# A change to a kernel

A Trainium2 kernel in raw Bass. Each change is traced through the code before it is run; then its result is given, and at the end why.

## The inputs

From the reference program:

~~~python
D_MODEL = 1024
BATCH = 1
SEQ = 512
DEPTH = 2
CHUNK = 64
N_META = 16
N_A_LAYERS = DEPTH // 2
N_B_LAYERS = DEPTH - N_A_LAYERS
S5_GROUP = 16
S5_GROUPS = D_MODEL // S5_GROUP
S5_STATE = 64
S5_MIN_STEP = 1e-3
S5_MAX_STEP = 1e-1
N_HEADS = 16
N_KV_HEADS = 4
HEAD_DIM = 64
GQ = N_HEADS // N_KV_HEADS
WINDOW = 128
WINDOW_CHUNKS = WINDOW // CHUNK
FFN_DIM = 2816
CONV_WIDTH = 3
RMS_EPS = 1e-6
NEG_INF = -1e30
kernel_name = 'yoco_s5_swa_sink_convffn_meta'
_drawn_inputs = setup_inputs
def setup_inputs(seed: int = 0) -> dict:
    key = jax.random.key(seed)
    ks = jax.random.split(key, 24)
    nrm = jax.random.normal
    f32 = jnp.float32
    D, F, G, P, Hc = D_MODEL, FFN_DIM, S5_GROUPS, S5_STATE, S5_GROUP
    qd, kvd = N_HEADS * HEAD_DIM, 2 * N_KV_HEADS * HEAD_DIM
    n_idx = jnp.arange(P, dtype=f32)
    return {
        'x': nrm(ks[0], (BATCH, SEQ, D), f32),
        'meta': nrm(ks[1], (N_META, D), f32),
        's5_norm': 1.0 + 0.02 * nrm(ks[2], (N_A_LAYERS, D), f32),
        's5_lambda_re': -0.5 + 0.01 * nrm(ks[3], (N_A_LAYERS, G, P), f32),
        's5_lambda_im': math.pi * n_idx + 0.01 * nrm(ks[4], (N_A_LAYERS, G, P), f32),
        's5_log_step': jax.random.uniform(ks[5], (N_A_LAYERS, G), f32, math.log(S5_MIN_STEP), math.log(S5_MAX_STEP)),
        's5_b_re': nrm(ks[6], (N_A_LAYERS, G, P, Hc), f32) * (2 * Hc) ** -0.5,
        's5_b_im': nrm(ks[7], (N_A_LAYERS, G, P, Hc), f32) * (2 * Hc) ** -0.5,
        's5_c_re': nrm(ks[8], (N_A_LAYERS, G, Hc, P), f32) * (2 * P) ** -0.5,
        's5_c_im': nrm(ks[9], (N_A_LAYERS, G, Hc, P), f32) * (2 * P) ** -0.5,
        's5_d': nrm(ks[10], (N_A_LAYERS, D), f32),
        's5_w_glu': nrm(ks[11], (N_A_LAYERS, D, 2 * D), f32) * D ** -0.5,
        'kv_norm': 1.0 + 0.02 * nrm(ks[12], (D,), f32),
        'w_kv': nrm(ks[13], (D, kvd), f32) * D ** -0.5,
        'attn_norm': 1.0 + 0.02 * nrm(ks[14], (N_B_LAYERS, D), f32),
        'w_q': nrm(ks[15], (N_B_LAYERS, D, qd), f32) * D ** -0.5,
        'sinks': 0.5 * nrm(ks[16], (N_B_LAYERS, N_HEADS), f32),
        'w_o': nrm(ks[17], (N_B_LAYERS, qd, D), f32) * qd ** -0.5,
        'ffn_norm': 1.0 + 0.02 * nrm(ks[18], (DEPTH, D), f32),
        'ffn_w_up': nrm(ks[19], (DEPTH, D, 2 * F), f32) * D ** -0.5,
        'ffn_conv': nrm(ks[20], (DEPTH, CONV_WIDTH, 2 * F), f32) * CONV_WIDTH ** -0.5,
        'ffn_w_down': nrm(ks[21], (DEPTH, F, D), f32) * F ** -0.5,
        'final_norm': 1.0 + 0.02 * nrm(ks[22], (D,), f32),
    }
def setup_inputs(seed=0):
    import zlib
    import numpy as np
    out = dict(_drawn_inputs(seed))
    spreads = {}
    factors = {'s5_norm': 5.671,
     's5_lambda_re': 8.0,
     's5_b_re': 2.898,
     's5_b_im': 2.92,
     's5_c_re': 2.888,
     's5_c_im': 2.876,
     'kv_norm': 8.0,
     'attn_norm': 8.0,
     'sinks': 4.288,
     'ffn_norm': 2.784,
     'final_norm': 2.825}
    for name, (base, spread) in spreads.items():
        noise = np.random.default_rng([zlib.crc32(name.encode()), seed]).standard_normal(out[name].shape)
        drawn = base * np.exp(spread * noise) if base else spread * noise
        out[name] = __import__('jax').numpy.asarray(drawn.astype(out[name].dtype))
    for name, factor in factors.items():
        out[name] = (out[name] * factor).astype(out[name].dtype)
    return out
~~~

## The kernel

This version passes the check below. Parts that the changes do not touch are left out, as marked.

~~~python
from contextlib import ExitStack
import numpy as np
import concourse.bass as bass
from concourse import mybir
F32 = mybir.dt.float32
F32R = mybir.dt.float32r
I32 = mybir.dt.int32
ACT = mybir.ActivationFunctionType
ALU = mybir.AluOpType
AX = mybir.AxisListType
P = 128
D = 1024
SEQ = 512
META = 16
L = SEQ + META
HALF = L // 2
KD = D // P
FFN = 2816
KF = FFN // P
EPS = 1e-6
G, S, HC = 64, 64, 16
T = 8
NC = L // T
# ... lines 24 to 37 left out
LIVE = (META - (CONV - 1)) // 4 * 4
MID = META + SEQ // 2
ALL_TOKENS = ((0, HALF), (HALF, L))
LIVE_TOKENS = ((LIVE, (LIVE + L) // 2), ((LIVE + L) // 2, L))
Q_LEAD = META - LIVE
Q_TOKENS = ((LIVE, MID), (MID - Q_LEAD, L))
# ... lines 44 to 49 left out
KC = KD // 2
# ... lines 51 to 61 left out
class Chain:
    def __init__(self, eng, sem):
        self.eng, self.sem, self.base, self.moving, self.k = eng, sem, 0, None, 0
    def did(self, ins):
        self.k += 1
        ins.then_inc(self.sem, 1)
# ... lines 68 to 71 left out
    def wait(self, value):
        self.eng.wait_ge(self.sem, value)
    def sync(self):
        self.eng.wait_ge(self.sem, self.value())
    def link(self, ins):
        self.did(ins)
        self.sync()
    def loop(self, i, per):
        self.base, self.k = self.base + self.k - per, 0
# ... lines 81 to 83 left out
        self.base, self.k, self.moving = self.base + per * (n + 1), 0, None
def trunk(nc, x, meta, s5_norm, s5_lambda_re, s5_lambda_im, s5_log_step, s5_b_re, s5_b_im, s5_c_re, s5_c_im,
          s5_d, s5_w_glu, kv_norm, w_kv, attn_norm, w_q, sinks, w_o, ffn_norm, ffn_w_up, ffn_conv, ffn_w_down,
          final_norm, out, k_scratch, v_scratch):
    first = (nc.sbuf_base + 31) // 32 * 8
# ... lines 89 to 92 left out
    class Zone:
        def __init__(self, col, cols):
            self.col, self.end = col, col + cols
        def put(self, name, cols, dtype=F32):
            assert self.col + cols <= self.end, (name, self.col + cols - self.end)
            t = at(name, self.col, cols, dtype)
            self.col += (cols + 7) // 8 * 8
            return t
# ... lines 101 to 106 left out
    Z_B = Z_A + 2 * KD * L
    Z_C = Z_B + 2 * KF * L
    C_COLS = last - first - Z_C
# ... lines 110 to 128 left out
    tiles = lambda t, n: t[:].rearrange("p (k n) -> p k n", k=n)
    za = Zone(Z_A, 2 * KD * L)
    xa_hi = tiles(za.put("xa_hi", KD * L, F32R), KD)
    xa_lo = tiles(za.put("xa_lo", KD * L, F32R), KD)
    zb = Zone(Z_B, 2 * KF * L)
    act_hi = tiles(zb.put("act_hi", KF * L, F32R), KF)
    act_lo = tiles(zb.put("act_lo", KF * L, F32R), KF)
# ... lines 136 to 140 left out
    za = Zone(Z_A, 2 * KD * L)
    xc = za.put("xc", T * D)
    za = Zone(Z_A, 2 * KD * L)
    zb = Zone(Z_B, 2 * KF * L)
# ... lines 145 to 156 left out
    zc = Zone(Z_C, C_COLS)
    phase = zc.put("phase", PAIRS * 2 * NV)[:].rearrange("p (q r c) -> p q r c", q=PAIRS, r=2)
    zrot = zc.put("zrot", 2 * 8 * NV)[:].rearrange("p (b q r c) -> p b q r c", b=2, q=4, r=2)
    gy = zc.put("gy", 2 * T * P)[:].rearrange("p (b t c) -> p b t c", b=2, t=T)
    lpow = [zc.put(f"lpow{r}", PAIRS * (T + 1))[:].rearrange("p (k q) -> p k q", k=T + 1) for r in range(2)]
    coef = [zc.put(f"coef{r}", PAIRS) for r in range(2)]
    rho = zc.put("rho", PAIRS)
    ph = [zc.put(f"ph{n}", 2 * PAIRS)[:].rearrange("p (r q) -> p r q", r=2) for n in range(2)]
    gain5 = zc.put("gain5", G)
    ssq5 = zc.put("ssq5", T)
    rst5 = zc.put("rst5", T)
    zp = Zone(Z_C, 2 * PAIRS * NC)
# ... lines 169 to 179 left out
    zh = Zone(Z_H, KD * L)
    win_t = zh.put("win_t", 2 * 2 * 4 * TH)[:].rearrange("p (b r q t h) -> p b r q t h", b=2, r=2, q=4, t=T)
    win = zh.put("win", 2 * 2 * 4 * P)[:].rearrange("p (b r q s) -> p b r q s", b=2, r=2, q=4)
    zr = Zone(Z_RAW, W_RAW)
# ... lines 184 to 188 left out
    zs = Zone(Z_SPL, W_SPL)
    braw = [zs.put(f"braw{r}", PAIRS * HC)[:].rearrange("p (q h) -> p q h", q=PAIRS) for r in range(2)]
    craw = [zs.put(f"craw{r}", KD * 2 * S)[:].rearrange("p (r t s) -> p r t s", r=KD, t=2) for r in range(2)]
    zs = Zone(Z_SPL, W_SPL)
    kern = zs.put("kern", 2 * 8 * TH)[:].rearrange("p (b q c) -> p b q c", b=2, q=8)
    zs = Zone(Z_SPL + 4 * TH * 7, W_SPL - 4 * TH * 7)
    bpad = [zs.put(f"bpad{r}", PAIRS * 2 * HC)[:].rearrange("p (q g h) -> p q g h", q=PAIRS, g=2) for r in range(2)]
    zc = Zone(Z_C, C_COLS)
    rinv = zc.put("rinv", L)
# ... lines 198 to 210 stand in the diff
    rden = tiles(zc.put("rden", 2 * NQ), 2)
    dint = zc.put("dint", KEYS * NQ, I32)
    zb = Zone(Z_B, 2 * KF * L)
    xq_hi = tiles(zb.put("xq_hi", KD * L, F32R), KD)
    xq_lo = tiles(zb.put("xq_lo", KD * L, F32R), KD)
    ao_hi = tiles(zb.put("ao_hi", KD * L, F32R), KD)
    ao_lo = tiles(zb.put("ao_lo", KD * L, F32R), KD)
    kvt = tiles(zb.put("kvt", 4 * L), 4)
    vtok = zb.put("vtok", 5 * 2 * P)[:].rearrange("p (n c) -> p n c", n=5)
    za = Zone(Z_A, 2 * KD * L)
# ... lines 221 to 227 left out
    za = Zone(Z_A, 2 * KD * L)
# ... lines 229 to 232 left out
    kv_v = w_kv.rearrange("(k p) c -> p k c", p=P)
    q_v = w_q[0].rearrange("(k p) c -> p k c", p=P)
    o_v = w_o[0].rearrange("(k p) c -> p k c", p=P)
    ctx = ExitStack()
    with ctx:
        sem = lambda name: ctx.enter_context(nc.semaphore(name))
        slot = [ctx.enter_context(nc.psum_tensor(f"slot{n}", [P, 2, 512], F32)) for n in range(4)]
        acc_of = lambda n: slot[n][:, :, 0:HALF]
# ... lines 241 to 246 stand in the diff
        consts_set, x_in, par_in, rows_in, b_in, c_in, g5_in, d_in, xt_in = (
            sem(n) for n in ("consts_set", "x_in", "par_in", "rows_in", "b_in", "c_in", "g5_in", "d_in", "xt_in"))
        angles_ready, sincos_ready, par_ready, ssq5_ready, rst5_ready, xn_ready = (
            sem(n) for n in ("angles_ready", "sincos_ready", "par_ready", "ssq5_ready", "rst5_ready", "xn_ready"))
        s5_full = sem("s5_full")
        s5_free = [sem(f"s5_free{n}") for n in range(4)]
        lpow_ready, cpow_ready, dskip_ready, toep_zero = (
            sem(n) for n in ("lpow_ready", "cpow_ready", "dskip_ready", "toep_zero"))
        win_t_ready, kern_d_ready = (sem(n) for n in ("win_t_ready", "kern_d_ready"))
        phase_1 = sem("phase_1")
        bpad_zero, bpad_ready, zpad_zero, zpad_ready, zpad_used = (
# ... lines 258 to 264 stand in the diff
                                                        "x_lo_done"))
        stat_full, stat_read, rinv_ready = (
            {p: sem(f"{n}_{p}") for p in ("glu", "dn0", "o")} for n in ("stat_full", "stat_read", "rinv_ready"))
        UPS = ("up0", "up1")
        up_evicted, tap_done, conv_gate, silu_done, act_done, act_hi_done, act_lo_done = (
            {p: sem(f"{n}_{p}") for p in UPS} for n in ("up_evicted", "tap_done", "conv_gate", "silu_done", "act_done",
                                                        "act_hi_done", "act_lo_done"))
        dint_set, dist_abs, dist_set, pads_zero = (sem(n) for n in ("dint_set", "dist_abs", "dist_set", "pads_zero"))
        kv_evicted, v_full, v_copied, k_written, v_written, k_in, v_in = (
            sem(n) for n in ("kv_evicted", "v_full", "v_copied", "k_written", "v_written", "k_in", "v_in"))
        xq_hi_done, xq_lo_done, q_evicted, scores_done, m_ready, exp_done, rden_ready, p_ready = (
            sem(n) for n in ("xq_hi_done", "xq_lo_done", "q_evicted", "scores_done", "m_ready", "exp_done",
                             "rden_ready", "p_ready"))
        pt_full, pt_copied, pv_done, ao_hi_done, ao_lo_done = (
            sem(n) for n in ("pt_full", "pt_copied", "pv_done", "ao_hi_done", "ao_lo_done"))
        hg_done, ot_full, ot_copied, fin_full, fin_rms, fin_rinv, scaled_act, scaled_dve, written = (
            sem(n) for n in ("hg_done", "ot_full", "ot_copied", "fin_full", "fin_rms", "fin_rinv", "scaled_act",
                             "scaled_dve", "written"))
        block = ctx.enter_context(nc.Block())
        fills = ["par", "c0", "c1"] + [f"u{b}" for b in range(8)]
# ... lines 285 to 289 left out
        fslot = lambda name: slot[fill_of[name] % 4]
# ... lines 291 to 299 left out
        def _(sp):
# ... lines 301 to 310 left out
            dma(crow[0:4 * KF, :].rearrange("q (r p) -> q r p", r=3),
# ... lines 312 to 417 left out
        def _(act):
            chain = Chain(act, act_chain)
            run = nc.scalar.activation
            def split(s, buf, landed, nk):
                act.wait_ge(raw_landed[buf], landed)
                act.wait_ge(slab_used, s - (NB - 1))
                run(buffer_of(w_hi_all, buf, nk), buffer_of(raw_all, buf, nk), ACT.Copy).then_inc(hi_done, 1)
            def split_at(base, m, q, nk):
                buf = q % NB
                first = base + q
# ... lines 428 to 433 left out
            run(pm["c"][0:PAIRS, :], pm["b"][0:PAIRS, :], ACT.Sin).then_inc(sincos_ready, 1)
# ... lines 435 to 437 left out
            for t in range(T):
                if t >= 2:
                    chain.wait(chain.value() - 1)
# ... lines 441 to 443 left out
            run(ssq5[0:NC, :], ssq5[0:NC, :], ACT.Sqrt, scale=1.0 / D, bias=eps[0:NC, :]).then_inc(ssq5_ready, 1)
            act.wait_ge(rst5_ready, 1)
            for t in range(T):
                run(xn[0:NC, :, t, :], xc[0:NC, t * D:(t + 1) * D].rearrange("c (g h) -> c g h", g=G), ACT.Copy,
                    scale=rst5[0:NC, t:t + 1]).then_inc(xn_ready, 1)
# ... lines 449 to 457 left out
            copied_wait(act, "par")
            for b in range(8):
                name = f"u{b}"
                full_wait(act, name)
                for n in range(8):
                    g = 8 * b + n
                    ins = run(u5[:, g, :], fslot(name)[:, n // 4, (n % 4) * NC:(n % 4 + 1) * NC], ACT.Copy,
                              scale=gain5[:, g:g + 1])
# ... lines 466 to 487 left out
            def glu_operand(k):
                name = f"t{k}"
                full_wait(act, name)
                for half in range(2):
                    ins = run(xa_hi[:, k, :].rearrange("p (c b t) -> p b t c", b=2, t=T // 2)[:, half],
                              fslot(name)[:, half, 0:4 * NC].rearrange("p (t c) -> p t c", t=4), ACT.Copy)
                ins.then_inc(glu_x_hi, 1)
            def stream(k):
                name = f"h{k}"
                full_wait(act, name)
                run(h[:, k, 0:META + 2 * P], fslot(name)[:, 0, 0:META + 2 * P], ACT.Copy)
                frees(run(h[:, k, META + 2 * P:L], fslot(name)[:, 1, 0:2 * P], ACT.Copy), name)
# ... lines 500 to 513 left out
            for b in range(NB):
                act.wait_ge(raw_landed[b], 16)
                run(buffer_of(w_hi_all, b, KC), buffer_of(raw_all, b, KC), ACT.Copy).then_inc(hi_done, 1)
# ... lines 517 to 521 left out
            def residual(p, m, par, g):
# ... lines 523 to 525 left out
                run(sq[:, par, :], tile_of(h, m), ACT.Square).then_inc(sq_done[p], 1)
                if g is not None:
                    mi = m if isinstance(m, int) else act.snap(m)
                    run(tile_of(xa_hi, mi), tile_of(h, mi), ACT.Copy, scale=column(gain(g), mi)
                        ).then_inc(x_hi_done[p], 1)
            def rms(p):
                act.wait_ge(stat_full[p], 1)
                run(halves(rinv[:, :]), acc_of(3), ACT.Sqrt, scale=1.0 / D, bias=eps[:, :]).then_inc(stat_read[p], 1)
            def gate(m, par):
# ... lines 535 to 537 left out
                run(halves(sig[:, par, :]), acc_of(2 * par + 1), ACT.Sigmoid).then_inc(glu_sig, 1)
            def glu_tile(m, par):
                if not (isinstance(m, int) and m == 0):
                    gate(m - 1, 1 - par)
                split_at(S_GLU, m, 4, KC)
                if not (isinstance(m, int) and m == 0):
                    residual("glu", m - 1, 1 - par, None)
# ... lines 545 to 548 left out
            with act.Fori(1, KD // 2) as i:
                for e in range(2):
                    glu_tile(act.snap(i * 2 + e), e)
            gate(KD - 1, 1)
            act.wait_ge(slab_used, S_UP0)
            for k in range(KD):
                if k == KD - 1:
                    residual("glu", k, 1, None)
                run(xa_hi[:, k, :], h[:, k, :], ACT.Copy, scale=gain(G_FFN[0])[:, k:k + 1]
                    ).then_inc(x_hi_done["glu"], 1)
            def up(p, l, base, before, nxt):
                real = (0, META)[l]
                def tap(q, m):
                    act.wait_ge(up_evicted[p], m * 2 + (q + 1))
# ... lines 563 to 573 stand in the diff
                def tile(m, nxt):
                    if isinstance(m, int) and m == 0:
                        rms(before)
                    else:
                        less = m - 1 if isinstance(m, int) else act.snap(m - 1)
                        tap(1, less)
                    split_at(base, m, 4, nxt[0])
                    if not (isinstance(m, int) and m == 0):
                        act_copy(less)
                    split_at(base, m, 5, nxt[1])
                    gate_tile(m)
                    split_at(base, m, 6, nxt[2])
                    split_at(base, m, 7, nxt[3])
                tile(0, (KC,) * 4)
                tile(1, (KC,) * 4)
                with act.Fori(1, KF // 2 - 1) as i:
                    for e in range(2):
                        tile(act.snap(i * 2 + e), (KC,) * 4)
                tile(KF - 2, (KC,) * 4)
                tile(KF - 1, DN)
                tap(1, KF - 1)
                act_copy(KF - 1)
            def down(p, base, g, nxt):
                def tile(m, par, after):
                    if not (isinstance(m, int) and m == 0):
                        residual(p, m - 1 if isinstance(m, int) else act.snap(m - 1), 1 - par, g)
                    if p == "dn0" and isinstance(m, int) and m == KD - 2:
                        act.wait_ge(dint_set, 2)
                        run(dist[:, :, :], dint[:, :].rearrange("p (n j) -> p n j", n=NQ), ACT.Abs
                            ).then_inc(dist_abs, 1)
                    if after:
                        for n in range(4):
                            split_at(base, m, 4 + n, after[n])
                    if p == "dn1" and not (isinstance(m, int) and m == 0):
                        out_copy(m - 1 if isinstance(m, int) else act.snap(m - 1), 1 - par)
                tile(0, 0, DN)
                tile(1, 1, DN)
                with act.Fori(1, KD // 2 - 1) as i:
                    for e in range(2):
                        tile(act.snap(i * 2 + e), e, DN)
# ... lines 614 to 618 left out
            def out_copy(m, par):
                act.wait_ge(ot_full, m + 1)
                o = otok[:, :, m * P:(m + 1) * P] if isinstance(m, int) else otok[:, :, bass.ds(act.snap(m * P), P)]
                run(o, slot[2 + par][:, 0, :].rearrange("p (n c) -> p n c", n=4), ACT.Copy).then_inc(ot_copied, 1)
            def attention():
                rms("dn0")
                for k in range(KD):
                    if k % 2 == 0:
                        split_at(S_KV, 0, 4 + k // 2, KC)
                    run(xq_hi[:, k, :], h[:, k, :], ACT.Copy, scale=gain(G_ATT)[:, k:k + 1]).then_inc(xq_hi_done, 1)
# ... lines 629 to 631 left out
                run(vtok[:, 0:4, :].rearrange("p n (a c) -> p a n c", a=2),
                    slot[2][:, :, :].rearrange("p a (n c) -> p a n c", n=4), ACT.Copy).then_inc(v_copied, 1)
                run(vtok[0:META, 4, :], slot[3][0:META, 0, 0:2 * P], ACT.Copy).then_inc(v_copied, 1)
                def heads(j, hp, par):
                    for t in range(GRP):
                        three = slice(GRP * t, GRP * (t + 1))
                        act.wait_ge(m_ready, hp * GRP + (t + 1))
                        for n in range(GRP * t, GRP * (t + 1)):
                            if n == GRP * t + 1:
                                run(esnk[:, par, three], mneg[:, par, three], ACT.Exp, bias=column(sink, hp))
                            ins = run(prob[:, par, n, :], prob[:, par, n, :], ACT.Exp, bias=mneg[:, par, n:n + 1],
# ... lines 643 to 648 left out
                    run(tile_of(ao_hi, hp, 0, META), slot[3][:, 0, 0:META], ACT.Copy).then_inc(ao_hi_done, 1)
# ... lines 650 to 673 left out
            run(rinv[:, 0:4], slot[3][:, 1, 0:4], ACT.Sqrt, scale=1.0 / D, bias=eps[:, :]).then_inc(fin_rms, 1)
            act.wait_ge(fin_rinv, 1)
            for n in (0, 2):
                run(otok[:, n, :], otok[:, n, :], ACT.Copy, scale=rinv[:, n:n + 1]).then_inc(scaled_act, 1)
        @block.tensor
        def _(pe):
# ... lines 680 to 797 left out
            def slab(s, chunks, buf, dst, x_hi, x_lo, ready=None, part=None, tokens=ALL_TOKENS):
                nk = sum(chunks)
                start, stop = part or (0, nk)
                k = 0
                for c, tiles_in_c in enumerate(chunks):
                    for kc in range(tiles_in_c):
                        if start <= k < stop:
                            if kc == 0:
                                pe.wait_ge(hi_done, s + (c + 1))
                                pe.wait_ge(lo_done, s + (c + 1))
                            if ready is not None:
                                ready(k)
                            hi, lo = tile_in(w_hi_all, buf + c, kc), tile_in(w_lo_all, buf + c, kc)
                            for n, (w, xx) in enumerate(((hi, x_hi), (hi, x_lo), (lo, x_hi))):
                                for half, (a, b) in enumerate(tokens):
                                    ins = mm(slot[dst][:, half, 0:b - a], w, xx[:, k, a:b],
                                             start=k == 0 and n == 0, stop=k == nk - 1 and n == 2)
                            if kc == tiles_in_c - 1:
                                ins.then_inc(slab_used, 1)
                        k += 1
            def operand_ready(p):
                def ready(k):
                    pe.wait_ge(x_hi_done[p], k + 1)
                    pe.wait_ge(x_lo_done[p], k + 1)
                return ready
            def statistics(p):
                pe.wait_ge(acc_done[p], KD)
                for half in range(2):
                    ins = mm(slot[3][:, half, 0:HALF], ones[:, :], acc[:, half * HALF:(half + 1) * HALF],
                             start=True, stop=True)
                ins.then_inc(stat_full[p], 1)
# ... lines 829 to 831 left out
            def glu_pair(m, e):
                for q in range(2):
                    if isinstance(m, int) and m < 2:
                        pe.wait_ge(s5_free[2 * e + q], N_FILLS[2 * e + q])
                    elif q == 0:
                        pe.wait_ge(glu_mul, m - 1)
                    slab(m * 4 + (S_GLU + 2 * q), (KC, KC), 2 * q, 2 * e + q, xa_hi, xa_lo,
                         ready=glu_ready if isinstance(m, int) and m == 0 and q == 0 else None)
            glu_pair(0, 0)
            glu_pair(1, 1)
# ... lines 842 to 861 stand in the diff
                        pe.wait_ge(act_hi_done[before], max(k + 1, W_AT[3]))
# ... lines 863 to 869 stand in the diff
                         ready=act_ready if isinstance(m, int) and m == 0 else None)
                    if hook is not None:
                        hook(m, e)
                tile(0, 0)
                tile(1, 1)
                with pe.Fori(1, KD // 2) as i:
                    for e in range(2):
                        tile(pe.snap(i * 2 + e), e)
            def attention():
                for q in range(4):
                    if q < 2:
                        pe.wait_ge(h_done["dn0"], KD - 1 + q)
                    if q == 3:
                        pe.wait_ge(stat_read["dn0"], 1)
                    slab(S_KV + 2 * q, (KC, KC), 2 * (q % 2), q, xa_hi, xa_lo,
                         ready=operand_ready("dn0") if q == 0 else None)
                    if q == 0:
                        statistics("dn0")
                def q_slab(hp, e, first=False, part=None):
                    def ready(k):
                        pe.wait_ge(xq_hi_done, k + 1)
                        pe.wait_ge(xq_lo_done, k + 1)
                    if first:
# ... lines 893 to 895 left out
                    slab(hp * 2 + S_Q, (KC, KC), 2 * e, 0, xq_hi, xq_lo, ready=ready if first else None, part=part,
                         tokens=Q_TOKENS)
                q_slab(0, 0, True)
                pe.wait_ge(kv_evicted, 4)
                for a in range(2):
                    for n in range(4):
                        tr(slot[2][:, a, n * P:(n + 1) * P], kvt[:, 2 + a, META + n * P:META + (n + 1) * P],
                           ident[:, :])
                    ins = tr(slot[3][0:META, 0, a * P:(a + 1) * P], kvt[:, 2 + a, 0:META], ident[:, :])
                ins.then_inc(v_full, 1)
                pe.wait_ge(v_copied, 2)
                bank = [slot[1][:, 0, :], slot[1][:, 1, :], slot[2][:, 0, :]]
                o_real, o_meta = slot[2][:, 1, :], slot[3][:, 0, :]
                def heads(j, hp, e, ahead):
# ... lines 910 to 918 left out
                    else:
# ... lines 920 to 922 left out
                        slab(S_O, (KC, KC), 0, 0, ao_hi, ao_lo, tokens=LIVE_TOKENS, part=(0, HP - 1))
# ... lines 924 to 960 left out
                with pe.Fori(1, KVH - 1) as j:
                    for e in range(2):
                        heads(j, pe.snap(j * 2 + e), e, True)
                heads(KVH - 1, HP - 2, 0, True)
                heads(KVH - 1, HP - 1, 1, False)
                def o_tile(m, e):
# ... lines 967 to 973 left out
                    slab(m * 2 + S_O, (KC, KC), 2 * e, e, ao_hi, ao_lo, tokens=LIVE_TOKENS,
                         part=(HP - 1, HP) if isinstance(m, int) and m == 0 else None)
                o_tile(0, 0)
                o_tile(1, 1)
                with pe.Fori(1, KD // 2) as i:
                    for e in range(2):
                        o_tile(pe.snap(i * 2 + e), e)
            up("up0", S_UP0, "glu", lambda q: pe.wait_ge(glu_mul, KD - 1 + q // 2), ALL_TOKENS)
            down("dn0", S_DN0, "up0", ALL_TOKENS)
            attention()
            up("up1", S_UP1, "o", lambda q: pe.wait_ge(h_done["o"], KD - 1 + min(q, 1)), LIVE_TOKENS)
# ... lines 985 to 991 stand in the diff
                    ins = tr(slot[2 + e][:, 0, n * P:(n + 1) * P], sig[:, e, META + n * P:META + (n + 1) * P],
                             ident[:, :])
                ins.then_inc(ot_full, 1)
            def hook(m, e):
                if isinstance(m, int):
                    if m >= 1:
                        out_tile(m - 1, 1 - e)
                else:
                    out_tile(pe.snap(m - 1), 1 - e)
            down("dn1", S_DN1, "up1", REAL_TOKENS, hook)
            out_tile(KD - 1, 1)
            pe.wait_ge(acc_done["dn1"], KD)
            for n in range(4):
                ins = mm(slot[3][:, 1, n:n + 1], acc[:, META + n * P:META + (n + 1) * P], ones[:, 0:1],
# ... lines 1006 to 1008 left out
        def _(dve):
            chain = Chain(dve, dve_chain)
            tt, ts, stt = nc.vector.tensor_tensor, nc.vector.tensor_scalar, nc.vector.scalar_tensor_tensor
            copy = nc.vector.tensor_copy
            link = chain.link
# ... lines 1014 to 1017 left out
            def exp_small(o, v, n, f, q, whole):
# ... lines 1019 to 1021 left out
                link(stt(f, n, -LN2_HI, v, ALU.mult, ALU.add))
                link(stt(f, n, -LN2_LO, f, ALU.mult, ALU.add))
                link(ts(q, f, 1.0 / 5040, None, ALU.mult))
                for c in (1.0 / 720, 1.0 / 120, 1.0 / 24, 1.0 / 6, 0.5, 1.0):
                    link(stt(q, q, c, f, ALU.add, ALU.mult))
# ... lines 1027 to 1029 left out
                link(stt(o, q, 1.0, whole.bitcast(F32), ALU.add, ALU.mult))
            def cmul(o, a, b, tmp):
# ... lines 1032 to 1034 left out
                chain.did(tt(tmp[1], a[1], b[0], ALU.mult))
                chain.sync()
                tt(o[0], o[0], tmp[0], ALU.subtract)
                chain.did(tt(o[1], o[1], tmp[1], ALU.add))
                chain.sync()
# ... lines 1040 to 1054 left out
            link(stt(a["a"], a["n"], -PI2_A, a["th"], ALU.mult, ALU.add))
            link(stt(a["a"], a["n"], -PI2_B, a["a"], ALU.mult, ALU.add))
            link(stt(a["a"], a["n"], -PI2_C, a["a"], ALU.mult, ALU.add))
# ... lines 1058 to 1081 left out
            full_wait(dve, "par")
# ... lines 1083 to 1096 left out
            copied_wait(dve, "par")
# ... lines 1098 to 1200 left out
            def glu_x_low(k):
                name = f"t{k}"
                dve.wait_ge(glu_x_hi, k + 1)
                for half in range(2):
                    view = lambda t: t[:, k, :].rearrange("p (c b t) -> p b t c", b=2, t=T // 2)[:, half]
                    ins = tt(view(xa_lo), fslot(name)[:, half, 0:4 * NC].rearrange("p (t c) -> p t c", t=4),
                             f32(view(xa_hi)), ALU.subtract)
# ... lines 1208 to 1231 left out
            def update(p, m, e, g, last_slab):
                dve.wait_ge(slab_used, last_slab)
                first, product = {"dn0": (0, acc_of), "o": (LIVE, live_of), "dn1": (META, real_of)}[p]
                hm = halves(tile_of(h, m, first))
                tt(hm, product(e), hm, ALU.add).then_inc(h_done[p], 1)
                if g is not None:
                    dve.wait_ge(x_hi_done[p], m + 1)
                    stt(tile_of(xa_lo, m), tile_of(h, m), column(gain(g), m), f32(tile_of(xa_hi, m)),
                        ALU.mult, ALU.subtract).then_inc(x_lo_done[p], 1)
            def inverse_rms(p, scaled=False):
                dve.wait_ge(stat_read[p], 1)
                nc.vector.reciprocal(rinv[:, :], rinv[:, :]).then_inc(rinv_ready[p], 1)
                dve.wait_ge(rinv_ready[p], 1)
                if scaled:
                    ts(rinv8[:, :], rinv[:, :], HD ** -0.5, None, ALU.mult).then_inc(rinv_ready[p], 1)
            def loop_2(n, body):
                body(0, 0)
                body(1, 1)
                k0 = chain.k
                with dve.Fori(1, n // 2) as i:
                    for e in range(2):
                        body(dve.snap(i * 2 + e), e)
                assert chain.k == k0, "the chain does not count here"
            def glu(m, e):
                dve.wait_ge(glu_sig, m + 1)
                tt(halves(sig[:, e, :]), acc_of(2 * e), halves(sig[:, e, :]), ALU.mult).then_inc(glu_mul, 1)
                dve.wait_ge(glu_mul, m + 1)
                tt(tile_of(h, m), tile_of(h, m), sig[:, e, :], ALU.add).then_inc(h_done["glu"], 1)
            for k in range(KD):
                copied_wait(dve, f"h{k}")
            loop_2(KD, glu)
            def up(p, l, before):
                inverse_rms(before)
                per = 3
                def tile(m):
                    w = lambda q, t: column(cw[:, l, t, :], m if q == 0 else (m + KF if isinstance(m, int)
                                                                              else dve.snap(m + KF)))
# ... lines 1269 to 1280 stand in the diff
                        else:
                            link(ins)
                    dve.wait_ge(silu_done[p], m + 1)
# ... lines 1284 to 1302 stand in the diff
                inverse_rms("dn0", scaled=True)
                dve.wait_ge(rinv_ready["dn0"], 2)
                for q in range(4):
                    dve.wait_ge(slab_used, S_KV + 2 * q + 2)
                    tt(halves(kvt[:, q, :]), acc_of(q), halves(rinv[:, :]), ALU.mult).then_inc(kv_evicted, 1)
                    for k in range(2 * q, 2 * q + 2):
                        dve.wait_ge(xq_hi_done, k + 1)
                        stt(xq_lo[:, k, :], h[:, k, :], gain(G_ATT)[:, k:k + 1], f32(xq_hi[:, k, :]),
                            ALU.mult, ALU.subtract).then_inc(xq_lo_done, 1)
                dve.wait_ge(dist_set, 1)
                bank = [slot[1][:, 0, :], slot[1][:, 1, :], slot[2][:, 0, :]]
                def q_out(hp, e):
# ... lines 1315 to 1317 left out
                    for x in range(2):
                        part = slice(x * HD, (x + 1) * HD)
                        tt(qt[part, e, 0:NCH, x, :].rearrange("p (a n) f -> p a n f", a=2),
                           slot[0][part, :, Q_LEAD:Q_LEAD + SEQ // 2].rearrange("p a (n f) -> p a n f", f=CH),
                           rinv8[part, META:L].rearrange("p (a n f) -> p a n f", a=2, f=CH), ALU.mult)
                        ins = tt(qt[part, e, NCH, x, LIVE:META], slot[0][part, 0, 0:Q_LEAD], rinv8[part, LIVE:META], ALU.mult)
                    ins.then_inc(q_evicted, 1)
                def heads(hp, e, ahead):
                    def scores(t):
# ... lines 1327 to 1329 left out
                        link(stt(s, dist[:, three, :], column(negslope, hp),
# ... lines 1331 to 1345 left out
                    for t in range(GRP):
                        if ahead and t == GRP - 1:
                            q_out(hp + 1 if isinstance(hp, int) else dve.snap(hp + 1), 1 - e)
# ... lines 1349 to 1356 left out
                    tt(tile_of(ao_lo, hp, META, L), slot[2][:, 1, :], f32(tile_of(ao_hi, hp, META, L)), ALU.subtract)
                    tt(tile_of(ao_lo, hp, 0, META), slot[3][:, 0, 0:META], f32(tile_of(ao_hi, hp, 0, META)), ALU.subtract
# ... lines 1359 to 1364 left out
                with dve.Fori(1, KVH - 1) as j:
                    chain.loop(j, per)
                    for e in range(2):
                        heads(dve.snap(j * 2 + e), e, True)
                chain.leave(KVH - 2, per)
# ... lines 1370 to 1380 left out
            def out_update(m, e):
# ... lines 1382 to 1385 left out
                ts(sig[:, e, :], tile_of(h, m), column(gain(G_FIN), m), None, ALU.mult).then_inc(hg_done, 1)
            loop_2(KD, out_update)
            dve.wait_ge(fin_rms, 1)
            nc.vector.reciprocal(rinv[:, 0:4], rinv[:, 0:4]).then_inc(fin_rinv, 1)
            dve.wait_ge(fin_rinv, 1)
            dve.wait_ge(ot_copied, KD)
            for n in (1, 3):
                ts(otok[:, n, :], otok[:, n, :], rinv[:, n:n + 1], None, ALU.mult).then_inc(scaled_dve, 1)
        @block.gpsimd
        def _(pool):
            chain = Chain(pool, pool_chain)
# ... lines 1397 to 1466 left out
            def add_square(p, m, par):
# ... lines 1468 to 1472 left out
                tt(acc[:, :], acc[:, :], sq[:, par, :], ALU.add).then_inc(acc_done[p], 1)
            def loop_2(n, body):
                body(0, 0, False)
                body(1, 1, False)
                if n > 4:
                    with pool.Fori(1, n // 2 - 1) as i:
                        for e in range(2):
                            body(pool.snap(i * 2 + e), e, False)
                body(n - 2, 0, False)
                body(n - 1, 1, True)
            less = lambda m: m - 1 if isinstance(m, int) else pool.snap(m - 1)
            is0 = lambda m: isinstance(m, int) and m == 0
            for b in range(NB):
                low(S_GLU + b, b, KC)
            def glu(m, e, last):
                low(m * 4 + (S_GLU + 4), 0, KC)
                if is0(m):
                    for name in ("y6", "y7"):
                        copied_wait(pool, name)
# ... lines 1492 to 1498 stand in the diff
                    low(m * 4 + (S_GLU + 4 + n), n, KC)
            loop_2(KD, glu)
            add_square("glu", KD - 1, 1)
            def up(p, base, before):
                def act_low(m):
                    pool.wait_ge(act_hi_done[p], m + 1)
                    real = {"up0": 0, "up1": META}[p]
                    tt(tile_of(act_lo, m, real), abuf[:, real:L], f32(tile_of(act_hi, m, real)), ALU.subtract).then_inc(act_lo_done[p], 1)
                def tile(m, e, last):
                    low(m * 4 + (base + 4), 0, DN[0] if last else KC)
                    if not is0(m):
                        act_low(less(m))
                    for n in range(1, 4):
                        low(m * 4 + (base + 4 + n), n, DN[n] if last else KC)
                loop_2(KF, tile)
                act_low(KF - 1)
            def distances(half):
# ... lines 1516 to 1520 left out
                io(d[part, 0:NCH, 0:BAND], pattern=[[0, NCH], [-1, BAND]], base=CH, channel_multiplier=1)
                io(d[part, 0:NCH, BAND:KEYS], pattern=[[CH, NCH], [-1, META]], base=META, channel_multiplier=1)
                io(d[part, NCH, 0:BAND], pattern=[[-1, BAND]], base=0, channel_multiplier=1)
                io(d[part, NCH, BAND:KEYS], pattern=[[-1, META]], base=0, channel_multiplier=1).then_inc(dint_set, 1)
                pool.wait_ge(dint_set, half + 1)
            def down(p, base, nxt):
                def tile(m, e, last):
                    if is0(m):
                        pool.wait_ge(act_done[{"dn0": "up0", "dn1": "up1"}[p]], KF)
                        pool.wait_ge(stat_full[{"dn0": "glu", "dn1": "o"}[p]], 1)
                        memset(acc[:, :], 0.0).then_inc(acc_zero[p], 1)
                    if not is0(m):
                        add_square(p, less(m), 1 - e)
                    if p == "dn0" and isinstance(m, int) and m < 2:
                        distances(m)
                    if not last or nxt:
                        for n in range(4):
                            low(m * 4 + (base + 4 + n), n, nxt if last else DN[n])
                loop_2(KD, tile)
                add_square(p, KD - 1, 1)
            def attention():
# ... lines 1542 to 1566 left out
                        low(hp * 2 + (S_Q + 4 + n), 2 * e + n, KC)
                heads(0, 0)
                heads(1, 1)
                with pool.Fori(1, KVH - 1) as j:
                    for e in range(2):
                        heads(pool.snap(j * 2 + e), e)
                heads(HP - 2, 0)
                heads(HP - 1, 1)
# ... lines 1575 to 1581 stand in the diff
                    for n in range(2):
                        low(m * 2 + (S_O + 4 + n), 2 * e + n, KC)
                loop_2(KD, o_tile)
                add_square("o", KD - 1, 1)
            up("up0", S_UP0, "glu")
            down("dn0", S_DN0, KC)
            attention()
            up("up1", S_UP1, "o")
# ... lines 1590 to 1608 left out
~~~

## The check

Each version is built for the chip and then run in the instruction-level simulator with its race detector on. The run must end, and the outputs must be finite and agree with the reference within bounds. A version can fail by a data race, a semaphore race, a deadlock, NaN or inf, wrong values, a read of memory that it has not written, or a refusal by the build. The simulator fills memory that was never written with NaN and refuses most reads of bytes that still belong to an earlier tile.

## Change 1, to the kernel above

~~~diff
--- before.py
+++ after.py
@@ -198,13 +198,12 @@
     rinv8 = zc.put("rinv8", L)
     acc = zc.put("acc", L)
     sq = tiles(zc.put("sq", 2 * L), 2)
-    ubuf = tiles(zc.put("ubuf", 2 * (L + 2)), 2)
     cbuf = tiles(zc.put("cbuf", 2 * L), 2)
+    sig = tiles(zc.put("sig", 2 * L), 2)
     abuf = zc.put("abuf", L)
-    sig = tiles(zc.put("sig", 2 * L), 2)
     dist = zc.put("dist", NQ * KEYS)[:].rearrange("p (n j) -> p n j", n=NQ)
     vcur = zc.put("vcur", NCH * HD)[:].rearrange("p (n d) -> p n d", n=NCH)
-    zc = Zone(Z_C + 3 * L + 2 * L, 2 * (L + 2) + 2 * L + L)
+    zc = Zone(Z_C + 3 * L + 2 * L, 2 * L + 2 * L)
     mneg = tiles(zc.put("mneg", 2 * NQ), 2)
     den = tiles(zc.put("den", 2 * NQ), 2)
     esnk = tiles(zc.put("esnk", 2 * NQ), 2)
@@ -241,6 +240,7 @@
         halves = lambda ap: ap.rearrange("p (a n) -> p a n", a=2)
         live_of = lambda n: slot[n][:, :, 0:(L - LIVE) // 2]
         real_of = lambda n: slot[n][:, :, 0:SEQ // 2]
+        ubuf_of = lambda q: slot[2 + q][:, :, :].rearrange("p a n -> p (a n)")
         raw_landed = [sem(f"raw_landed{b}") for b in range(NB)]
         hi_done, lo_done, slab_used = sem("hi_done"), sem("lo_done"), sem("slab_used")
         act_chain, dve_chain, pool_chain = sem("act_chain"), sem("dve_chain"), sem("pool_chain")
@@ -258,7 +258,7 @@
             sem(n) for n in ("bpad_zero", "bpad_ready", "zpad_zero", "zpad_ready", "zpad_used"))
         toep_in = [sem(f"toep_in{b}") for b in range(4)]
         glu_x_hi = sem("glu_x_hi")
-        glu_sig, glu_mul, ubuf_zero = sem("glu_sig"), sem("glu_mul"), sem("ubuf_zero")
+        glu_sig, glu_mul = sem("glu_sig"), sem("glu_mul")
         RES = ("glu", "dn0", "o", "dn1")
         h_done, sq_done, acc_zero, acc_done, x_hi_done, x_lo_done = (
             {p: sem(f"{n}_{p}") for p in RES} for n in ("h_done", "sq_done", "acc_zero", "acc_done", "x_hi_done",
@@ -563,11 +563,11 @@
                     if not isinstance(m, int) or m >= 1:
                         act.wait_ge(act_done[p], m)
                     w = column(cw[:, l, 2, :], q * KF + m if isinstance(m, int) else act.snap(m + q * KF))
-                    run(cbuf[:, q, real:L], ubuf[:, q, 2 + real:L + 2], ACT.Copy, scale=w).then_inc(tap_done[p], 1)
+                    run(cbuf[:, q, real:L], ubuf_of(q)[:, 2 + real:L + 2], ACT.Copy, scale=w).then_inc(tap_done[p], 1)
                 def gate_tile(m):
                     tap(0, m)
                     act.wait_ge(conv_gate[p], m + 1)
-                    run(cbuf[:, 0, real:L], cbuf[:, 0, real:L], ACT.Silu).then_inc(silu_done[p], 1)
+                    run(ubuf_of(0)[:, 2 + real:L + 2], cbuf[:, 0, real:L], ACT.Silu).then_inc(silu_done[p], 1)
                 def act_copy(m):
                     act.wait_ge(act_done[p], m + 1)
                     run(tile_of(act_hi, m, real), abuf[:, real:L], ACT.Copy).then_inc(act_hi_done[p], 1)
@@ -842,20 +842,23 @@
             with pe.Fori(1, KD // 2) as i:
                 for e in range(2):
                     glu_pair(pe.snap(i * 2 + e), e)
-            def up(p, base, before, slots_free, tokens):
-                for q in range(4):
-                    slots_free(q)
-                    if q == 3:
-                        pe.wait_ge(stat_read[before], 1)
-                    slab(base + 2 * q, (KC, KC), 2 * (q % 2), q, xa_hi, xa_lo,
-                         ready=operand_ready(before) if q == 0 else None, tokens=tokens)
-                    if q == 0:
-                        slots_free(3)
-                        statistics(before)
+            def up(p, base, before, slot_free, tokens):
+                def tile(m):
+                    for q in range(2):
+                        if isinstance(m, int) and m == 0:
+                            slot_free(q)
+                        else:
+                            pe.wait_ge(up_evicted[p], m * 2 + (q - 1))
+                        slab(m * 4 + (base + 2 * q), (KC, KC), 2 * q, q, xa_hi, xa_lo, tokens=tokens,
+                             ready=operand_ready(before) if isinstance(m, int) and m == 0 and q == 0 else None)
+                        if isinstance(m, int) and m == 0 and q == 0:
+                            slot_free(3)
+                            statistics(before)
+                tile(0)
+                tile(1)
                 with pe.Fori(1, KF // 2) as i:
-                    for q in range(4):
-                        pe.wait_ge(up_evicted[p], i * 4 + (q - 3))
-                        slab(i * 8 + (base + 2 * q), (KC, KC), 2 * (q % 2), q, xa_hi, xa_lo, tokens=tokens)
+                    for e in range(2):
+                        tile(pe.snap(i * 2 + e))
             def down(p, base, before, tokens, hook=None):
                 def act_ready(k):
                     if k == 0 or k >= W_AT[3]:
@@ -863,7 +866,7 @@
                         pe.wait_ge(act_lo_done[before], max(k + 1, W_AT[3]))
                 def tile(m, e):
                     if isinstance(m, int) and m < 2:
-                        pe.wait_ge(up_evicted[before], 2 * KF - 3 + e)
+                        pe.wait_ge(up_evicted[before], 2 * KF - 1 + e)
                     else:
                         pe.wait_ge(h_done[p], m - 1)
                     slab(m * 4 + base, DN, 0, e, act_hi, act_lo, tokens=tokens,
@@ -985,7 +988,7 @@
             def out_tile(m, e):
                 pe.wait_ge(hg_done, m + 1)
                 if isinstance(m, int) and m < 2:
-                    pe.wait_ge(up_evicted["up1"], 2 * KF - 1 + m)
+                    pe.wait_ge(act_hi_done["up1"], KF)
                 else:
                     pe.wait_ge(ot_copied, m - 1)
                 for n in range(4):
@@ -1269,12 +1272,14 @@
                     first = isinstance(m, int) and m == 0
                     for q in range(2):
                         dve.wait_ge(slab_used, m * 4 + ((S_UP0, S_UP1)[l] + 2 * q + 2))
-                        tt(halves(ubuf[:, q, 2 + live:L + 2]), acc_of_q(q, m), halves(rinv[:, live:L]), ALU.mult
+                        if q == 0 and not first:
+                            dve.wait_ge(act_done[p], m)
+                        tt(halves(ubuf_of(q)[:, 2 + live:L + 2]), (acc_of, live_of)[l](q), halves(rinv[:, live:L]), ALU.mult
                            ).then_inc(up_evicted[p], 1)
                         dve.wait_ge(tap_done[p], m * 2 + (q + 1))
-                        link(stt(cbuf[:, q, real:L], ubuf[:, q, 1 + real:L + 1], w(q, 1), cbuf[:, q, real:L],
+                        link(stt(cbuf[:, q, real:L], ubuf_of(q)[:, 1 + real:L + 1], w(q, 1), cbuf[:, q, real:L],
                                  ALU.mult, ALU.add))
-                        ins = stt(cbuf[:, q, real:L], ubuf[:, q, real:L], w(q, 0), cbuf[:, q, real:L],
+                        ins = stt(cbuf[:, q, real:L], ubuf_of(q)[:, real:L], w(q, 0), cbuf[:, q, real:L],
                                   ALU.mult, ALU.add)
                         if q == 0:
                             ins.then_inc(conv_gate[p], 1)
@@ -1284,19 +1289,17 @@
                     if not first:
                         dve.wait_ge(act_hi_done[p], m)
                         dve.wait_ge(act_lo_done[p], m)
-                    tt(abuf[:, real:L], cbuf[:, 0, real:L], cbuf[:, 1, real:L], ALU.mult).then_inc(act_done[p], 1)
-                par = [0]
+                    tt(abuf[:, real:L], ubuf_of(0)[:, 2 + real:L + 2], cbuf[:, 1, real:L], ALU.mult).then_inc(act_done[p], 1)
                 live, real = ((0, 0), (LIVE, META))[l]
-                def acc_of_q(q, m):
-                    return (acc_of, live_of)[l](2 * par[0] + q)
-                dve.wait_ge(ubuf_zero, l + 1)
+                if l == 0:
+                    for q in range(2):
+                        pad = nc.vector.memset(ubuf_of(q)[:, 0:2], 0.0)
+                    chain.link(pad)
                 for m in range(2):
-                    par[0] = m
                     tile(m)
                 with dve.Fori(1, KF // 2) as i:
                     chain.loop(i, 2 * per)
                     for e in range(2):
-                        par[0] = e
                         tile(dve.snap(i * 2 + e))
                 chain.leave(KF // 2 - 1, 2 * per)
             def attention():
@@ -1492,7 +1495,6 @@
                     pool.wait_ge(s5_full, len(fills))
                     memset(acc[:, :], 0.0).then_inc(acc_zero["glu"], 1)
                     memset(vcur[0:CH, 0, :], 0.0)
-                    memset(ubuf[:, :, 0:2], 0.0).then_inc(ubuf_zero, 1)
                 else:
                     add_square("glu", less(m), 1 - e)
                 for n in range(1, 4):
@@ -1575,7 +1577,6 @@
                 pool.wait_ge(stat_full["dn0"], 1)
                 memset(acc[:, :], 0.0).then_inc(acc_zero["o"], 1)
                 pool.wait_ge(ao_lo_done, HP)
-                memset(ubuf[:, :, 0:2], 0.0).then_inc(ubuf_zero, 1)
                 def o_tile(m, e, last):
                     if not is0(m):
                         add_square("o", less(m), 1 - e)
~~~

### Trace

1. Hunks in order.
 - Zone: `ubuf` leaves SBUF, `sig` moves ahead of `abuf`, `dist` and `vcur` slide down, and the overlay for `mneg`...`dint` becomes 4L columns.
 - `ubuf_of(q)` is a flat view of PSUM `slot[2 + q]`, 1024 fp32 columns over two banks.
 - Semaphore `ubuf_zero` is removed.
 - ACT: taps read `ubuf_of(q)`, and Silu writes `ubuf_of(0)`.
 - PE `up`: slots 0 and 1 only, with new waits on `up_evicted`.
 - PE `down` waits for 2*KF-1+e; `out_tile` waits for `act_hi_done["up1"]`.
 - DVE: evicts slot q into slot 2+q, multiplies from slot 2, and sets the pads once when l == 0.
 - Pool: both `ubuf` memsets are removed.

2. Space. L = 528, a multiple of 8. The start offset 5L = 2640 follows rinv, rinv8, acc and sq. Then cbuf is 2640..3696, sig 3696..4752, abuf 4752..5280, and dist starts at 5280. The old ubuf took 1060 rounded to 1064, so dist and vcur move down 1064. The overlay is 2112 columns. NCH = 8, NQ = 9 (three groups of three), KEYS = 192 + 16 = 208 from the window, chunk and meta sizes. `dint` is 1872; the four small tensors take 24 each, 96 in all. The sum is 1968, under 2112 by 144 columns. It fits.

3. Who else lives in the overlay? It now covers cbuf and most of sig. `distances` writes dint in dn0 after `act_done` reaches KF, so every DVE read of cbuf is over. sig was last read in `glu`, before up0, and is next written by `hg_done` code in dn1, after dint became dist in dn0. In up1, ACT writes cbuf over mneg and den only after `up_evicted["up1"]`. DVE gives that after its attention code and after a PE slab that depends on the whole attention result. The reads of the small tensors are therefore behind it.

4. Moved sig and vcur against S5 data in Z_C. sig now covers columns that `phase` and `zrot` used. Its first write is the glu sigmoid, behind glu matmuls that PE issues after all S5 work; matmuls complete in program order. The consumers of phase feed that work. vcur moves onto the likely range of gy (NV is left out). Its early memset stands behind `pool.wait_ge(s5_full, len(fills))` and the y copies, so those operands have been consumed. Some S5 lines are left out, and nothing printed contradicts this.

5. Operand legality. Evict: `tt(halves(ubuf_of(q)[...]), (acc_of, live_of)[l](q), halves(rinv...))` has one PSUM input, one SBUF input and a PSUM fp32 output. Each `stt` has ubuf in PSUM and cbuf in SBUF. The final `tt` has slot 2 and cbuf. The Trainium skill's PSUM page allows a VectorE instruction at most one PSUM tensor input; no instruction here has two. All PSUM writes are fp32. GpSimd no longer touches ubuf, which is required now. The flat columns 2..530 cross into the second bank; the slot is contiguous, and the one-bank limit is stated for a matmul output. The advanced-details page says one instruction may read several banks. For cross-bank writes it gives no separate rule; the elements are still whole fp32 words.

6. Pads. up0 reads `ubuf_of(q)[:, 0:L]`, so columns 0 and 1 must be zero. Statistics for "glu" writes slot 3 columns 0..263 of both banks. Can it come after the memset? `inverse_rms(before)` waits `stat_read`, which follows the ACT read of slot 3, which follows the matmuls. No. Slot 2 was last read by DVE's glu product, earlier on its queue and followed by DVE's own wait on `glu_mul`. Only the second memset carries the increment, but VectorE is strict FIFO, so its completion covers the first. Evict and Silu write from column 2, so the pads survive 22 tiles.

7. up1 pads. live = 12, real = 16: evict writes columns 14..529, while the taps and convolution read from 16. Column 16 is written, and the zero pad is never read. Statistics for "o" overwriting old pads does no harm.

8. Slot 2 in a tile. Tile 0: DVE evicts (up_evicted 1), ACT taps (tap_done 1), DVE runs two stt, the second giving conv_gate 1. ACT waits conv_gate 1 and writes Silu to slot 2. During this, can DVE hit the same banks? It reads slot 1 and writes slot 3. DVE then waits `silu_done` 1 before the product reads slot 2. Tile 1 evicts only after `act_done` 1. Middle tile m = 10: evict waits 10, ACT taps at up_evicted 21, Silu waits conv_gate 11. Last tile m = 21: evict waits 21, tap at 43. No overlap of ACT and DVE in slot 2.

9. Slot 3. Evict q = 1 gives 2m+2; ACT `tap(1, m)` reads; DVE waits tap_done 2m+2, then its stt pair reads, and `link(ins)` closes it. The next evict into slot 3 is after both. No ACT instruction touches slot 3 during the DVE reads.

10. PE accumulators. Tile m, q = 0 waits 2m-1, the slot 0 evict of tile m-1; q = 1 waits 2m. For m = 1 these are 1 and 2; for m = 10, 19 and 20; for m = 21, 41 and 42. Slabs `m*4 + base + 2q` with buffers 0 and 2 match the former order. On entry to up0, glu_mul 7 frees slots 0 and 1 (tile 6), and statistics waits 8 for slot 3. On entry to up1, h_done 7 frees slot 0 and 8 frees slot 1 and covers slot 3.

11. Does halving the slots deadlock? PE tile m+1 q = 0 needs evict 2m+1, which needs only PE tile m, rinv and act_done m. ACT tile m makes `act_copy(m-1)` after split 4, which needs the first slab of tile m; PE gets there with 2m-1. Product m-1 needs tap_done 2m, already issued by ACT before that split. Pool lowers slab 0 before `act_low`, and act_hi comes from the same ACT tile. Split 6 of tile m needs PE q = 1, which waits 2m, given once DVE evicts tile m-1. At tile 0, ACT `rms` needs statistics, which PE issues after q = 0 without any eviction. The circle stays open.

12. Leaving `up`. down tile 0 waits 43, the last slot 0 evict; tile 1 waits 44. Attention's statistics writes slot 3 after acc_done of dn0, and its slabs write slot 2 later; down already required act_hi and act_lo to KF, so product 21 and all taps are done. `out_tile` waits act_hi_done KF, which follows ACT's last tap of slot 3 and DVE's last read of slot 2.

13. Chain count. The pad link adds one before the loop; `loop` takes base + k - per, so that one stays in base. Three links per tile equal per = 3, and two tiles give 2*per. The removed `ubuf_zero` has no printed use left.

14. No fault was found. The riskiest new access is Silu's write into slot 2, closed by `act.wait_ge(conv_gate[p], m + 1)` on one side and the silu_done and act_done waits on the other. Remaining doubt lies in left-out lines around the moved SBUF columns and in the cross-bank PSUM write. The forecast is a pass.

Verdict before the run: it passes the check (chance of passing: 84 in 100).

### Result

The version passed the check. It also gave the right result on a Trainium2 chip.

## Why change 1 passed

A near version failed with a data race:

~~~text
RaceCondition: Single-core race (core 0)
WRITE(dint_146) without proper synchronization with prior op READ(abuf_138) which is Pool instruction #229, but this WRITE is only synchronized with Pool instructions through #225.
Prior Instruction I-9078 :  PL TensorTensor wait:S[act_hi_done_up0]>=22 out=[dt.float32r@act_lo_63_set+11088:[[11616, 128], [1, 528]]] in=[dt.float32@abuf_138_set:[[528, 128], [1, 528]], dt.float32@act_hi_62_set+11088:[[11616, 128], [1, 528]]] op=AluOpType.subtract  update:S[act_lo_done_up0]++1
Current Instruction I-9083 :  PL Iota wait:S[stat_full_glu]>=1 out=[dt.int32@dint_146_set:[[1296, 64], [144, 8], [1, 128]]] pattern=[[0, 8], [-1, 128]] base=64 channel_multiplier=1 
~~~

From that version to this one:

~~~diff
--- before.py
+++ after.py
@@ -200,9 +200,9 @@
     sq = tiles(zc.put("sq", 2 * L), 2)
     cbuf = tiles(zc.put("cbuf", 2 * L), 2)
+    sig = tiles(zc.put("sig", 2 * L), 2)
     abuf = zc.put("abuf", L)
-    sig = tiles(zc.put("sig", 2 * L), 2)
     dist = zc.put("dist", NQ * KEYS)[:].rearrange("p (n j) -> p n j", n=NQ)
     vcur = zc.put("vcur", NCH * HD)[:].rearrange("p (n d) -> p n d", n=NCH)
-    zc = Zone(Z_C + 3 * L + 2 * L, 2 * L + L + 2 * L)
+    zc = Zone(Z_C + 3 * L + 2 * L, 2 * L + 2 * L)
     mneg = tiles(zc.put("mneg", 2 * NQ), 2)
     den = tiles(zc.put("den", 2 * NQ), 2)
~~~

The place most easily broken is the overlay that starts at column 5L, `zc = Zone(Z_C + 3 * L + 2 * L, 2 * L + 2 * L)`. With L = 528 it spans 2640 to 4752. Four small tensors take 96 columns, and the message gives dint 1296, so dint spans 2736 to 4032.

`cbuf` is 2640 to 3696. In the near version `abuf` came next, 3696 to 4224, so dint covered its first 336 columns. Pool's own `act_low(KF - 1)` read of abuf (the TensorTensor waiting `act_hi_done_up0` >= 22) was not known to Pool as complete when Pool's Iota wrote dint. Between them the printed lines have only waits on `act_done` and `stat_full_glu`; none of them waits for `act_lo_done_up0`. By the message, the Iota was synchronized with Pool only through #225, and the read is #229.

Here `sig` follows cbuf, and abuf starts at 4752, the zone's end. Dint now lies over cbuf and 336 columns of sig. The Pool wait on `act_done` at KF covers cbuf: the last product follows Silu and both convolutions. In `glu`, ACT's writes of sig come before DVE's accesses (`glu_sig`), and those are earlier on DVE than that last product, so the same `act_done` wait covers them. Before the sig write in `out_update`, ACT has turned dint into dist. The rule comes from the message: issue order on Pool does not order a write after an unfinished Pool read.

The trace in hindsight. The forecast was right. Step 3 decided it, by naming cbuf and sig under the overlay and closing both. It never asks about abuf or Pool's `act_low(KF - 1)`, whose read `act_done` does not cover; the placement in step 2, abuf at 4752, closes that unsaid.

Step 2 is false: "KEYS = 192 + 16 = 208". It is 128 + 16 = 144, so dint is 1296, not 1872; the sum 1392, not 1968; the spare 720, not 144. Step 3's "most of sig" is false too: the zone spans all of sig, and dint reaches only 336 of its 1056 columns.

Step 4 rested on left-out lines and a guess about gy. The pass settles the races there and the cross-bank PSUM access for the simulator; the right chip result supports the latter on the chip.

To carry over. When tensors are reordered beneath an overlay, recompute which ones the overlay's writes reach, and check that each covered tensor's last reader is waited for, including a reader on the writer's own Pool queue.
